# A change to a kernel

A Trainium2 kernel in raw Bass. Each change is traced through the code before it is run; then its result is given, and at the end why.

## The inputs

From the reference program:

~~~python
D_MODEL = 1024
BATCH = 1
SEQ = 1024
DEPTH = 1
MIX_WIDTH = D_MODEL
SB_HEADS = 8
SB_HEAD_DIM = 64
SB_WIDTH = SB_HEADS * SB_HEAD_DIM
SB_SCALE = SB_HEAD_DIM ** -0.5
MLA_HEADS = 4
QK_NOPE = 128
QK_ROPE = 64
V_DIM = 128
Q_LORA = 256
KV_LORA = 128
MLA_WIDTH = MLA_HEADS * V_DIM
MLA_SCALE = (QK_NOPE + QK_ROPE) ** -0.5
ROPE_BASE = 10000.0
IN_COLS = 3 * SB_WIDTH + Q_LORA + KV_LORA + QK_ROPE
D_FF = 4 * D_MODEL
BLOCK_Q = 128
NORM_EPS = 1e-6
_first_inputs = first_inputs
_narrow_inputs = first_inputs
DEPTH_2 = 2
BLOCK = 128
HEAD_DIM = 64
N_HEADS_FOX = 16
N_HEADS_DIL = 16
WIDTH_FOX = N_HEADS_FOX * HEAD_DIM
WIDTH_DIL = N_HEADS_DIL * HEAD_DIM
DIL_PATTERNS = ((128, 1), (512, 4), (2048, 16))
N_HEADS_RET = 4
RET_QK_DIM = 256
RET_V_DIM = 512
RET_CHUNK = 128
ROT_BASE = 10000.0
EPS = 1e-6
NEG = -1e30
N_EVEN = (DEPTH_2 + 1) // 2
N_ODD = DEPTH_2 // 2
EVEN_IN = 4 * WIDTH_FOX + N_HEADS_FOX + 4 * WIDTH_DIL
EVEN_MIX = WIDTH_FOX + WIDTH_DIL
f32 = jnp.float32
def setup_inputs(seed=0):
    out = dict(first_inputs(seed))
    for name, value in second_inputs(seed + 1).items():
        if name != "x":
            out[name + "_2"] = value
    return out
def setup_inputs(seed=0):
    import zlib
    import numpy as np
    out = dict(_drawn_inputs(seed))
    spreads = {}
    factors = {'even_norm_2': 8.0, 'even_b_f_2': 3.947, 'odd_norm_2': 64.0, 'final_norm_2': 7.38}
    for name, (base, spread) in spreads.items():
        noise = np.random.default_rng([zlib.crc32(name.encode()), seed]).standard_normal(out[name].shape)
        drawn = base * np.exp(spread * noise) if base else spread * noise
        out[name] = __import__('jax').numpy.asarray(drawn.astype(out[name].dtype))
    for name, factor in factors.items():
        out[name] = (out[name] * factor).astype(out[name].dtype)
    return out
~~~

## The kernel

This version passes the check below. Parts that the changes do not touch are left out, as marked.

~~~python
from contextlib import ExitStack
import numpy as np
import concourse.bass as bass
from concourse import mybir
ALU = mybir.AluOpType
ACT = mybir.ActivationFunctionType
F32 = mybir.dt.float32
FR = mybir.dt.float32r
BF16 = mybir.dt.bfloat16
I32 = mybir.dt.int32
P = 128
SEQ = 1024
D = 1024
KT = D // P
TT = SEQ // P
HALF = 512
EPS = 1e-6
NEG = -1e30
SB_HEADS, SB_DIM = 8, 64
SB_WIDTH = SB_HEADS * SB_DIM
MLA_HEADS, NOPE, ROPE, V_DIM = 4, 128, 64, 128
Q_LORA, KV_LORA = 256, 128
# ... lines 23 to 29 left out
RET_HEADS, RET_QK, RET_V = 4, 256, 512
# ... lines 31 to 37 left out
    def __init__(self, sem):
        self.sem = sem
        self.base = 0
    def at(self, v):
        return v + self.base
    def close(self, counts):
        self.base += counts
# ... lines 45 to 52 left out
    half = RET_QK // 2
# ... lines 54 to 64 left out
def program(nc, x, positions, attn_norm_g, w_in, q_a_norm_g, w_q_b, kv_a_norm_g, w_kv_b, sb_out_norm_g,
# ... lines 66 to 70 left out
    def allocator(ctx, stage):
        def sb(name, shape, dt=F32):
            return ctx.enter_context(nc.sbuf_tensor(f"{stage}_{name}", shape, dt))
        return sb
    sb0 = allocator(top, "all")
    ps = top.enter_context(nc.psum_tensor("ps", [P, 8, HALF], F32))
# ... lines 77 to 82 left out
    stored = sem("stored")
    squares = sem("squares")
    squares_dve = sem("squares_dve")
    mean_sq = sem("mean_sq")
    ln_done = sem("ln_done")
    root = sem("root")
# ... lines 89 to 91 left out
    hi_done = sem("hi_done")
    lo_done = sem("lo_done")
    w_raw = [sem(f"w_raw{i}") for i in range(5)]
    w_go = sem("w_go")
    w_hi = sem("w_hi")
    w_lo = sem("w_lo")
    w_used = sem("w_used")
    dense_done = sem("dense_done")
    dense_out = sem("dense_out")
# ... lines 101 to 110 left out
    scores_ready = sem("scores_ready")
# ... lines 112 to 117 left out
    av_done = sem("av_done")
# ... lines 119 to 122 left out
    soft_act = sem("soft_act")
# ... lines 124 to 127 left out
    stats_done = sem("stats_done")
# ... lines 129 to 132 left out
    step_dve = sem("step_dve")
# ... lines 134 to 162 left out
    UH = sb0("u_hi", [P, KT, SEQ], FR)
    UL = sb0("u_lo", [P, KT, SEQ], FR)
# ... lines 165 to 168 left out
    ones = sb0("ones", [P, P])
    R = sb0("roots_spread", [P, SEQ])
    small = sb0("small", [P, P])
    LATENTS = (Q_LORA + KV_LORA) // P
    NGAIN = 5 * KT + LATENTS
    gain_cols = small[:, 0:NGAIN]
    sums = small[:, NGAIN:NGAIN + 4 * KT].rearrange("p (a t) -> p a t", t=TT)
# ... lines 176 to 182 left out
    flat = lambda g: g.rearrange("a n -> (a n)")
    one = lambda g: g.rearrange("a k n -> (a k) n")
# ... lines 185 to 189 left out
        def _(act):
            load_exp_and_ln()
        @block.sync
        def _(sp):
            sp.sem_inc(stored.sem, 16)
        @block.vector
        def _(dve):
            for m in h_out:
                dve.sem_inc(m.sem, 16)
            dve.sem_inc(head_out.sem, 1)
            dve.sem_inc(y_out.sem, 1)
        @block.gpsimd
        def _(pool):
            nc.gpsimd.memset(ident[:], 0.0).then_inc(step_pool.sem, 1)
            nc.gpsimd.memset(mask_causal[:], 0.0).then_inc(step_pool.sem, 1)
            nc.gpsimd.memset(mask_strict[:], 0.0).then_inc(step_pool.sem, 1)
            nc.gpsimd.memset(ones[:], 1.0)
            pool.wait_ge(step_pool.sem, step_pool.at(3))
            nc.gpsimd.affine_select(out=ident[:], in_=ident[:], compare_op=ALU.not_equal, fill=1.0, base=0,
                                    pattern=[[-1, P]], channel_multiplier=1).then_inc(step_pool.sem, 1)
            nc.gpsimd.affine_select(out=mask_causal[:], in_=mask_causal[:], compare_op=ALU.is_ge, fill=NEG,
                                    base=0, pattern=[[-1, P]], channel_multiplier=1)
            nc.gpsimd.affine_select(out=mask_strict[:], in_=mask_strict[:], compare_op=ALU.is_gt, fill=NEG,
                                    base=0, pattern=[[-1, P]], channel_multiplier=1)
            pool.wait_ge(step_pool.sem, step_pool.at(4))
            nc.gpsimd.tensor_copy(ident16[:], ident[:]).then_inc(step_pool.sem, 1)
# ... lines 216 to 219 left out
    def rstd_chain_act(act, v, ln, r):
        act.wait_ge(mean_sq.sem, mean_sq.at(1))
        nc.scalar.activation(ln, v, ACT.Ln).then_inc(ln_done.sem, 1)
        act.wait_ge(ln_done.sem, ln_done.at(1))
        nc.scalar.activation(r, ln, ACT.Exp, scale=-0.5).then_inc(root.sem, 1)
# ... lines 225 to 240 left out
    def norm_stage(stage, segments, src=None, resident=None, dest=None, in_place=False, hi=None, lo=None, save=None,
                   ahead=None, opening=True, beside=None):
        ctx = ExitStack()
        sb = allocator(ctx, stage)
# ... lines 245 to 254 left out
        ss, v, ln, r, q = (stat[:, i] for i in range(5))
# ... lines 256 to 260 left out
        block = nc.Block()
# ... lines 262 to 286 left out
            def _(pool):
                if ahead is not None:
                    w, per, unit = ahead
                    w_open_pool(pool, w)
                    for u in range(w.slots):
                        w_split(pool, w, 0, per, u, fresh=True)
                if beside is not None:
                    beside(pool)
# ... lines 295 to 354 left out
            def _(pe):
                if ahead is not None:
                    w_open_pe(pe, ahead[0], opening)
                if turning:
                    for t in range(TT):
                        pe.wait_ge(normed.sem, normed.at(t + 1))
                        for g in range(ng):
                            n = ng * t + g
                            if n >= 4:
                                pe.wait_ge(lo_done.sem, lo_done.at(n - 3))
                            for c, k in enumerate(groups[g]):
                                last = nc.tensor.transpose(ps[:, n % 4, c * P:c * P + P],
                                                           xn[:, t % 2, k * P:k * P + P], ident[:])
                            last.then_inc(turned.sem, 1)
# ... lines 369 to 386 left out
    def turn_norm_stage(stage, segments, hi, lo, src=None, resident=None, save=None, ahead=None, opening=True,
                        beside=None, diagonal=None, more=(), idle=(0, 0)):
        ctx = ExitStack()
        sb = allocator(ctx, stage)
# ... lines 391 to 394 left out
        GT_ = TT // 2
# ... lines 396 to 414 left out
        block = nc.Block()
        with block:
# ... lines 417 to 438 left out
            def _(pool):
                if ahead is not None:
                    w, per, unit = ahead
                    w_open_pool(pool, w)
                    pool.wait_ge(normed.sem, normed.at(TT))
                    for u in range(w.slots):
                        w_split(pool, w, 0, per, u, fresh=True)
                if beside is not None:
                    beside(pool)
# ... lines 448 to 478 left out
            def _(dve):
# ... lines 480 to 512 left out
                def diagonals(g):
                    ss, v, ln, r, q = group_stat(g)
# ... lines 515 to 596 left out
    def turn_act(act, gain, twice=False):
        v, ln = roots[:, 2, :], roots[:, 3, :]
# ... lines 599 to 613 left out
        for half in range(2):
# ... lines 615 to 667 left out
    class Slots:
        def __init__(self, parts):
            self.parts = parts
        def __getitem__(self, at):
# ... lines 672 to 681 stand in the diff
                                          for parts, t in zip((base.raw, base.hi, base.lo) if base else (0, 0, 0),
                                                              (raw, hi, lo)))
    def w_load(sp, w, it, per, u, parts):
        sp.wait_ge(w_lo.sem, w_lo.at(it * per + u + 1))
        for dst, src in parts(w.raw[:, u % w.slots, :]):
            sp.dma_start(dst, src).then_inc(w_raw[u % w.slots].sem, 16)
    def w_open_pool(pool, w):
        pool.sem_inc(w_lo.sem, w.slots)
    def w_open_low(pool):
        pool.sem_inc(w_lo.sem, LOW_UNITS)
    def w_open_pe(pe, w, opening=True):
        pe.sem_inc(w_used.sem, w.slots - (1 if opening else 0))
# ... lines 694 to 697 left out
    def w_split(pool, w, it, per, u, loads=1, fresh=False, narrow=0):
        s = u % w.slots
        uses = per // w.slots
        pool.wait_ge(w_raw[s].sem, w_raw[s].at((it * uses + u // w.slots + 1) * 16 * loads))
        if not fresh:
            pool.wait_ge(w_used.sem, w_used.at(it * per + u + 1))
        pool.sem_inc(w_go.sem, 1)
        raw, hi, lo = w.raw[:, s, :], w.hi[:, s, :], w.lo[:, s, :]
        if u < narrow:
            raw, hi, lo = apart(raw, RET_QK), together(hi, RET_QK), together(lo, RET_QK)
# ... lines 708 to 712 left out
    def w_close(w, rounds, per, opening=True):
# ... lines 714 to 730 left out
    def w_split_all(pool, w, rounds, per, ahead, narrow=0):
# ... lines 732 to 742 left out
    def turn_ident(dst, times):
        for _ in range(times):
            nc.tensor.transpose(dst, ident[:], ident[:])
    def product(dst, lhs, rhs, first, last, opens=False):
# ... lines 747 to 755 left out
    def dense_unit(w, u, dst, half, opens=False):
        tiles = w_tiles(w, u)
# ... lines 758 to 767 left out
    def out_unit(weight):
        rows = weight.rearrange("(k p) n -> p k n", p=P)
# ... lines 770 to 781 left out
    def ret_unit(weight):
        rows = weight.rearrange("(k p) n -> p k n", p=P)
        qk_w, v_w = RET_HEADS * RET_QK, RET_HEADS * RET_V
        def unit(it, u):
            if u < 4:
                a, base = u % 2, qk_w * (u // 2)
                return lambda raw: [(raw.rearrange("p (k c) -> p k c", c=RET_QK),
                                     rows[:, 4 * a:4 * a + 4, bass.ds(it * RET_QK + base, RET_QK)])]
            if u < 8:
                a = u - 4
                return lambda raw: [(raw.rearrange("p (k c) -> p k c", c=RET_V),
                                     rows[:, 2 * a:2 * a + 2, bass.ds(it * RET_V + 2 * qk_w, RET_V)])]
            return cols(weight, it * RET_V + 2 * qk_w + v_w + (u - 8) * P)
# ... lines 795 to 801 stand in the diff
        ND = 2 * per
        KN, QN, VN, RC, RS = (X[:, i, :] for i in range(5))
        NEXT = (KN, QN, VN)
        QHL, KHH, KLO = (sb(name, [P, 2, SEQ], FR) for name in ("q_hi_lo", "k_hi_hi", "k_lo"))
        V = sb("v", [P, 2, TT, P])
# ... lines 807 to 810 left out
        PT = sb("probsT", [P, RING, HALF])
# ... lines 812 to 822 stand in the diff
        O = ps[:, 6, :]
        DENSE = ps[:, 7, :]
        CYCLES = 8
        NCY = CYCLES * rounds
        STEPS = 3 * CYCLES
# ... lines 828 to 838 left out
        def index(long, c):
            if long:
                return 2 * c - 1 if c else 0
            return 2 * c + 2 if c + 1 < NCY else 2 * NCY - 1
# ... lines 843 to 855 left out
        PIECES = [1] * STEPS
        PIECES[2] = PIECES[5] = PIECES[8] = PIECES[20] = 2
        PIECES[9] = PIECES[21] = PIECES[22] = PIECES[23] = 0
# ... lines 859 to 873 left out
        def main(hh):
# ... lines 875 to 880 stand in the diff
            def _(sp):
                sp.dma_start(pos, positions.rearrange("b s -> (b s)").partition_broadcast(P))\
                    .then_inc(step_pos.sem, 16)
                sp.dma_start(rf[:], tables["rope"]).then_inc(step_pos.sem, 16)
                for p in range(1, rounds):
                    for u in range(per):
                        w_load(sp, w, p, per, u, cols(weight, p * P + bases[u]))
                for v, unit in enumerate(low_units + latent_units):
                    w_load(sp, w, rounds + v // per, per, v % per, unit)
            @block.gpsimd
            def _(pool):
                nc.gpsimd.memset(KLO[SB_DIM:P, 0, :].bitcast(F32), 0.0).then_inc(step_pool.sem, 1)
                pool.wait_ge(step_pool.sem, step_pool.at(1))
# ... lines 894 to 911 stand in the diff
                    m = main(hh)
                    n = 2 * (2 * p + hh)
                    pool.wait_ge(dense_out.sem, dense_out.at(ND * p + 2))
# ... lines 915 to 917 left out
                    pool.sem_inc(w_go.sem, 1)
                    nc.gpsimd.tensor_copy(KHH[m, hh, :], KN[m, :]).then_inc(doubled.sem, 1)
# ... lines 920 to 928 left out
                for p in range(1, rounds):
                    split_unit(per * (p + 1))
                    split_keys(p, 0)
                    split_unit(per * (p + 1) + 1)
# ... lines 933 to 941 stand in the diff
                    n, piece = e // 4, e % 4
# ... lines 943 to 945 left out
                    tiles = w_tiles(w, u)
# ... lines 947 to 949 left out
                    if piece == 3:
                        last.then_inc(dense_done.sem, 1)
                def turn_v(p, g):
                    pe.wait_ge(dense_out.sem, dense_out.at(ND * p + ND))
# ... lines 954 to 959 left out
                def scores(long, c):
# ... lines 961 to 965 left out
                        pe.wait_ge(doubled.sem, doubled.at(2 * g + 2))
                    before = c - 2 if long else c - 1
                    if before >= 0:
                        pe.wait_ge(scores_taken.sem, scores_taken.at(index(long, before) + 1))
                    qt = rows_of(long, c)
                    S, at, n = scores_of(long, c), slice(qt * P, qt * P + P), width(long, c)
                    for c0 in range(0, n, HALF):
                        c1 = max(min(c0 + HALF, n), c0 + 2 * P)
# ... lines 974 to 977 left out
                def turn(h):
                    long, c, js = blocks_of(h)
                    if js[0] == 0:
                        pe.wait_ge(probs_ready.sem, probs_ready.at(index(long, c) + 1))
# ... lines 982 to 986 left out
                def weigh(h):
# ... lines 988 to 995 left out
                    for i, j in enumerate(js):
# ... lines 997 to 1002 stand in the diff
# ... lines 1003 to 1008 left out
                for h in range(3 * NCY):
# ... lines 1010 to 1016 left out
                    if h and k != 1:
# ... lines 1018 to 1023 stand in the diff
                        eighth(nxt, e, DENSE)
                    if k == 1:
                        weigh(h - 1)
# ... lines 1027 to 1032 stand in the diff
                    u, half = n // 2, n % 2
# ... lines 1034 to 1040 left out
                    act.wait_ge(dense_done.sem, dense_done.at(ND * p + n + 1))
                    nc.scalar.activation(NEXT[u][:, half * HALF:(half + 1) * HALF], src, ACT.Copy,
                                         scale=SB_DIM ** -0.5 if u == 1 and p < rounds else 1.0)\
                        .then_inc(dense_out.sem, 1)
                def split_of(p, hh, i):
# ... lines 1046 to 1049 left out
                    act.wait_ge(dense_out.sem, dense_out.at(ND * p + 2 + 2 * i))
# ... lines 1051 to 1105 left out
                for h in range(3 * NCY):
# ... lines 1107 to 1125 left out
                    if nxt < rounds:
                        for hh, i in SPLITS.get(s, ()):
# ... lines 1128 to 1136 stand in the diff
                    g = 2 * p + hh
# ... lines 1138 to 1141 left out
                def v_rows(p, g):
                    dve.wait_ge(v_turned.sem, v_turned.at(2 * p + g + 1))
                    nc.vector.tensor_copy(V[:, p % 2, 4 * g:4 * g + 4, :],
                                          DENSE.rearrange("p (t c) -> p t c", c=P)).then_inc(v_out_dve.sem, 1)
                def later(long, c):
# ... lines 1147 to 1153 left out
                    if before >= 0:
                        dve.wait_ge(probs_ready.sem, probs_ready.at(index(long, before) + 1))
# ... lines 1156 to 1158 left out
                    nc.vector.tensor_tensor(r, S, r, ALU.subtract).then_inc(scores_taken.sem, 1)
# ... lines 1160 to 1211 left out
                for h in range(3 * NCY):
# ... lines 1213 to 1224 left out
                    if nxt < rounds:
                        if s == 15:
                            split_lo_of(nxt, 0)
                        if s >= STEPS - 2:
# ... lines 1229 to 1234 stand in the diff
        for n in range(UNITS - per, UNITS):
            w_raw[n % per].close(raw_ready(n))
# ... lines 1237 to 1257 left out
    def even_stage(stage, kinds, rounds, weight, bases, b_f, w, after, X):
        ctx = ExitStack()
        sb = allocator(ctx, stage)
        per = 4
        total = rounds * len(kinds)
        starts = [i * rounds for i in range(len(kinds))]
        QN, KN, VN, GN = (X[:, i, :] for i in range(4))
        NEXT = (QN, KN, VN, GN)
# ... lines 1266 to 1282 left out
        bias = X[:, 6:8, :]
# ... lines 1284 to 1291 left out
        S = [ps[:, 0:2, :].rearrange("p b c -> p (b c)"), ps[:, 2:4, :].rearrange("p b c -> p (b c)")]
        T = [ps[:, 4, :], ps[:, 5, :]]
        O = ps[:, 6, :]
        HALF_BANK = (7, 1, 3, 7, 7, 1, 3, 7)
        ND = 8
# ... lines 1297 to 1299 left out
        first = [0] + ends[:-1]
# ... lines 1301 to 1332 left out
        block = nc.Block()
        with block:
# ... lines 1335 to 1370 left out
            def _(pool):
# ... lines 1372 to 1375 left out
                def split(pair, u):
                    s = u % w.slots
                    pool.wait_ge(w_raw[s].sem, w_raw[s].at((pair * 2 + u // 2 + 1) * 16))
                    pool.wait_ge(dense_done.sem, dense_done.at(ND * pair + 2 * u - 2))
                    pool.sem_inc(w_go.sem, 1)
                    nc.gpsimd.tensor_copy(w.hi[:, s, :], w.raw[:, s, :]).then_inc(w_hi.sem, 1)
                    pool.wait_ge(w_hi.sem, w_hi.at(pair * per + u + 1))
                    nc.gpsimd.tensor_tensor(w.lo[:, s, :], w.raw[:, s, :], w.hi[:, s, :].bitcast(F32),
                                            ALU.subtract).then_inc(w_lo.sem, 1)
# ... lines 1385 to 1918 left out
    def latent_units(q_b, kv_b):
# ... lines 1920 to 1931 left out
        def nope(raw):
# ... lines 1933 to 1942 stand in the diff
        KV_ROOT = r[:, TT:2 * TT]
        QT = Q_LORA // P
# ... lines 1945 to 1950 left out
        def k_cols(h):
            at = slice(h * (NOPE + V_DIM), h * (NOPE + V_DIM) + NOPE)
# ... lines 1953 to 1959 stand in the diff
                JOBS += [("rp", it, half), ("rs", it, half)]
# ... lines 1961 to 1963 left out
        ROPES = [n for n, job in enumerate(JOBS) if job[0] in ("rp", "rs")]
# ... lines 1965 to 1971 stand in the diff
                engine.wait_ge(rot_step.sem, rot_step.at(3 * (i // 2) + i % 2 + 1))
            elif n in ON_ACT:
                engine.wait_ge(dense_out.sem, dense_out.at(ON_ACT.index(n) + 1))
            else:
                engine.wait_ge(part_done.sem, part_done.at(ON_DVE.index(n) + 1))
        def main(hh):
# ... lines 1978 to 1994 stand in the diff
                        last = nc.tensor.matmul(ps[:, SPREAD + t // 4, t % 4 * P:t % 4 * P + P], ones[:],
# ... lines 1996 to 2010 stand in the diff
                    if job == "v":
# ... lines 2012 to 2016 left out
                    else:
                        for k in range(QT):
                            lhs = q_cols(k, j) if job == "qn" else rope_cols(0 if job == "rp" else 1, j, k)
                            last = product(dst, lhs, (CH[:, k, at], CL[:, k, at]), k == 0, k == QT - 1)
# ... lines 2021 to 2032 stand in the diff
                    at = slice(half * HALF, half * HALF + HALF)
                    act.wait_ge(dense_done.sem, dense_done.at(n + 1))
                    if job == "qn":
                        ins = nc.scalar.activation(QN[:, j, at], ps[:, n % BANKS, :], ACT.Copy)
                    else:
                        ins = nc.scalar.activation(V[:, j, :], ps[:, n % BANKS, :], ACT.Copy,
                                                   scale=KV_ROOT[:, j:j + 1])
                    ins.then_inc(dense_out.sem, 1)
                def rope_hi(it):
                    act.wait_ge(rot_step.sem, rot_step.at(6 * it + 6))
                    for hh in range(2):
# ... lines 2044 to 2053 stand in the diff
                        rope_hi(1)
                act.wait_ge(spread_done.sem, spread_done.at(1))
                for half in range(2):
                    nc.scalar.activation(R[:, half * HALF:(half + 1) * HALF], ps[:, SPREAD + half, :], ACT.Copy)\
                        .then_inc(spread_out.sem, 1)
# ... lines 2059 to 2071 stand in the diff
                    at = slice(half * HALF, half * HALF + HALF)
                    n = ROPES[4 * it + 2 * half]
                    b = 6 * it + 3 * half
                    dve.wait_ge(dense_done.sem, dense_done.at(n + 1))
                    nc.vector.tensor_tensor(QR[:, at], ps[:, n % BANKS, :], RC[:, at], ALU.mult)\
                        .then_inc(rot_step.sem, 1)
                    dve.wait_ge(dense_done.sem, dense_done.at(n + 2))
# ... lines 2079 to 2083 left out
                    nc.vector.tensor_tensor(QR[:, at], QR[:, at], TR, ALU.add).then_inc(rot_step.sem, 1)
                def rope_lo(it):
                    for hh in range(2):
                        dve.wait_ge(split_hi.sem, split_hi.at(1 + 2 * it + hh + 1))
                        nc.vector.tensor_tensor(QRP[main(1 - hh), 2 * it + hh, :], QR[main(hh), :],
                                                QRP[main(hh), 2 * it + hh, :].bitcast(F32), ALU.subtract)\
                            .then_inc(split_lo.sem, 1)
# ... lines 2091 to 2100 stand in the diff
                dve.wait_ge(split_hi.sem, split_hi.at(3))
# ... lines 2102 to 2108 left out
                nc.vector.tensor_tensor(KRL, KR[:], KRH.bitcast(F32), ALU.subtract).then_inc(split_lo.sem, 1)
                for n in ON_DVE:
# ... lines 2111 to 2113 left out
                    dve.wait_ge(dense_done.sem, dense_done.at(n + 1))
                    nc.vector.tensor_tensor(KN[:, j, at], ps[:, n % BANKS, :], R[:, at], ALU.mult)\
# ... lines 2116 to 2123 stand in the diff
        spread_out.close(2)
        dense_done.close(len(JOBS))
        dense_out.close(len(ON_ACT))
        part_done.close(len(ON_DVE))
        rot_step.close(12)
# ... lines 2129 to 2141 stand in the diff
        junk, gains = R[:, 0:W], R[:, W:2 * W]
        xn = sb("xn", [P, 2, W])
        sums = sb("sums", [P, 5, TT])
        ss, v, ln, r, q = (sums[:, i, :] for i in range(5))
        SL = ps[:, 0:2, :].rearrange("p b c -> p (b c)")
        SS = ps[:, 2, :]
        T = [ps[:, 3, :], ps[:, 4, :]]
        O = [ps[:, 5, :], ps[:, 6, :]]
        TURN = ps[:, 7, :]
        CYCLES = 4
        NCY = CYCLES * MLA_HEADS
# ... lines 2153 to 2159 left out
        def index(long, c):
            if long:
                return 2 * c - 1 if c else 0
            return 2 * c + 2 if c + 1 < NCY else 2 * NCY - 1
# ... lines 2164 to 2184 left out
        block = nc.Block()
        with block:
            @block.sync
            def _(sp):
                sp.dma_start(bias[:], tables["causal"]).then_inc(table_in.sem, 16)
                sp.dma_start(gains, g_sb.partition_broadcast(P)).then_inc(gain_in.sem, 16)
                of = OM.rearrange("(t p) d -> p t d", p=P)
                for i in range(4):
                    sp.dma_start(x[:, 2 * i:2 * i + 2, :], of[:, 2 * i:2 * i + 2, 0:W]).then_inc(tile_in[i].sem, 16)
# ... lines 2194 to 2417 left out
        raw, hi, lo = w.raw[:, u, :], w.hi[:, u, :], w.lo[:, u, :]
# ... lines 2419 to 2423 left out
    def out_stage(stage, ktiles, weight, residual, X, from_dram, w, ahead, before_loads=None, squared=False, save=None,
                  first_gain=None, following=None, narrow=False):
        ctx = ExitStack()
        sb = allocator(ctx, stage)
        per = ktiles // 2
# ... lines 2429 to 2437 left out
        block = nc.Block()
        with block:
            @block.sync
            def _(sp):
                if first_gain is not None:
                    sp.dma_start(first_gains[:], first_gain.partition_broadcast(P)).then_inc(gain_in.sem, 16)
                w_load_all(sp, w, 2, per, out_unit(weight), ahead)
                if following is not None:
                    sp.wait_ge(w_lo.sem, w_lo.at(2 * per + w.slots))
                    for u in range(w.slots):
                        for dst, src in following(0, u)(w.raw[:, u, :]):
                            sp.dma_start(dst, src).then_inc(w_raw[u].sem, 16)
                if save is not None:
                    rows = save.rearrange("(t p) d -> p t d", p=P)
                    for i in range(4):
                        sp.wait_ge(added.sem, added.at(2 * TT + 2 * i + 2))
                        sp.dma_start(rows[:, 2 * i:2 * i + 2, :], X[:, 2 * i:2 * i + 2, :]).then_inc(saved.sem, 16)
            @block.gpsimd
            def _(pool):
                w_split_all(pool, w, 2, per, ahead)
                if following is not None:
                    pool.wait_ge(w_lo.sem, w_lo.at(2 * per + w.slots))
                    split_following(pool, w, 0, 2 * per, 2 * per + 1, narrow)
# ... lines 2461 to 2545 left out
    def mlp_stage(stage, up, down, h, w, few, save, first_gain, following):
        ctx = ExitStack()
        sb = allocator(ctx, stage)
        GT_ = 4
        rounds = D_FF // (GT_ * P)
        per = 2 * GT_
# ... lines 2552 to 2560 left out
        block = nc.Block()
        with block:
            @block.sync
            def _(sp):
                for u in range(few.slots, w.slots):
                    for dst, src in unit(0, u)(w.raw[:, u, :]):
                        sp.dma_start(dst, src).then_inc(w_raw[u].sem, 16)
                sp.dma_start(first_gains[:], first_gain.partition_broadcast(P)).then_inc(gain_in.sem, 16)
                w_load_all(sp, w, rounds, per, unit, True)
                sp.wait_ge(w_lo.sem, w_lo.at(total + w.slots))
                for u in range(few.slots):
                    for dst, src in following(0, u)(w.raw[:, u, :]):
                        sp.dma_start(dst, src).then_inc(w_raw[u].sem, 16)
                rows = save.rearrange("(t p) d -> p t d", p=P)
                for i in range(4):
                    sp.wait_ge(added.sem, added.at(4 + 16 * (rounds - 1) + TT + 2 * i + 2))
                    sp.dma_start(rows[:, 2 * i:2 * i + 2, :], h[:, 2 * i:2 * i + 2, :]).then_inc(saved.sem, 16)
# ... lines 2578 to 2717 left out
    def retention_stage(stage, weight, w, after, X):
        ctx = ExitStack()
        sb = allocator(ctx, stage)
        per = 12
# ... lines 2722 to 2725 left out
        rows = sb("rows", [P, 2, SEQ])
# ... lines 2727 to 2729 left out
        V = sb("v", [P, TT, RET_V])
# ... lines 2731 to 2738 left out
        S = [ps[:, 0:2, :].rearrange("p b c -> p (b c)"), ps[:, 2:4, :].rearrange("p b c -> p (b c)")]
        block = nc.Block()
        with block:
            @block.sync
            def _(sp):
                sp.dma_start(COS[:], tables["ret_cos"]).then_inc(gain_in.sem, 16)
                sp.dma_start(SIN[:], tables["ret_sin"]).then_inc(gain_in.sem, 16)
                w_load_all(sp, w, RET_HEADS, per, ret_unit(weight), True)
                sp.wait_ge(w_lo.sem, w_lo.at(RET_HEADS * per + w.slots))
                for u in range(w.slots):
                    for dst, src in after(0, u)(w.raw[:, u, :]):
                        sp.dma_start(dst, src).then_inc(w_raw[u].sem, 16)
                sp.wait_ge(stored.sem, stored.at(16 * 2))
                rows_load(sp, ROWS)
# ... lines 2753 to 3020 left out
        stats_done.close(3 * TT * R_)
        newton.close(4 * TT * R_)
# ... lines 3023 to 3031 stand in the diff
    residual = ExitStack()
# ... lines 3033 to 3046 stand in the diff
    KRH, KRL = UL[:, 4, :], UL[:, 5, :]
    mla = ExitStack()
    sbm = allocator(mla, "latent0")
# ... lines 3050 to 3058 stand in the diff
                    hi=UH[:, KT // 2:, :], lo=UL[:, KT // 2:, :], ahead=(w, KT // 2, out_unit(one(w_o))), idle=(10, 14))
    out_stage("wo", KT, one(w_o), x2, X, False, w, True, squared=True, following=mlp_unit(one(w_up), one(w_down)))
    held, w4 = weights_for("mlp", 4, w)
# ... lines 3062 to 3094 left out
~~~

## The check

Each version is built for the chip and then run in the instruction-level simulator with its race detector on. The run must end, and the outputs must be finite and agree with the reference within bounds. A version can fail by a data race, a semaphore race, a deadlock, NaN or inf, wrong values, a read of memory that it has not written, or a refusal by the build. The simulator fills memory that was never written with NaN and refuses most reads of bytes that still belong to an earlier tile.

## Change 1, to the kernel above

~~~diff
--- before.py
+++ after.py
@@ -672,10 +672,10 @@
             rows, s, columns = at
             return self.parts[s][rows, columns]
     class Weights:
-        def __init__(self, sb, slots, base=None):
+        def __init__(self, sb, slots, base=None, sb_raw=None):
             old = base.slots if base else 0
             self.slots = slots
-            raw = sb("w_raw", [P, slots - old, SEQ])
+            raw = (sb_raw or sb)("w_raw", [P, slots - old, SEQ])
             hi = sb("w_hi", [P, slots - old, SEQ], FR)
             lo = sb("w_lo", [P, slots - old, SEQ], FR)
             self.raw, self.hi, self.lo = (Slots((parts.parts if base else []) + [t[:, s, :] for s in range(slots - old)])
@@ -795,7 +795,12 @@
         return unit
     LOW_UNITS = 5
     LATENT_UNITS = 3
-    def stick_stage(stage, rounds, weight, bases, w, low_units, latent_units, latent_kv, X, KR):
+    EARLY = 2
+    LATENT_PIECES = [(0, 0), (1, 0), (0, 1), (1, 1), (2, 0), (2, 1)]
+    def latent_gain(k):
+        return gain_cols[:, 5 * KT + k:5 * KT + k + 1]
+    SUMS_AT = slice(3 * P, 3 * P + 2 * TT)
+    def stick_stage(stage, rounds, weight, bases, w, low_units, latent_units, X, KR, CH, CL, PIECES_OF):
         ctx = ExitStack()
         sb = allocator(ctx, stage)
         per = 3
@@ -812,11 +817,14 @@
         Y = X[:, 7, :].rearrange("p (t c) -> p t c", t=TT)
         rf = sb("rf", [P, 2])
         TMP = sb("rope_part", [P, HALF])
+        SQ = V[:, 0, :, :].rearrange("p t c -> p (t c)")
         ang, turns = ZL[:, 0, :], ZL[:, 1, :]
         A, B = RL[:, 0, :], RL[:, 1, :]
         pos = PL[:, 0, :].bitcast(I32)
         UNITS = per * rounds + LOW_UNITS + LATENT_UNITS
         ROPE_HALVES = range(2 * per, 2 * LOW_UNITS)
+        SUMS_BEFORE = (8, 9)
+        QT = Q_LORA // P
         SL = [ps[:, 0:2, :].rearrange("p b c -> p (b c)"), ps[:, 2:4, :].rearrange("p b c -> p (b c)")]
         SS = ps[:, 4, :]
         T = ps[:, 5, :]
@@ -875,6 +883,15 @@
             return slice(hh * SB_DIM, (hh + 1) * SB_DIM)
         def following(h):
             return h // STEPS + 1
+        def piece_hi(act, k, half):
+            at = slice(half * HALF, half * HALF + HALF)
+            nc.scalar.activation(CH[:, k, at], NEXT[k][:, at], ACT.Copy, scale=latent_gain(k)).then_inc(hi_done.sem, 1)
+        def piece_lo(dve, i, k, half):
+            at = slice(half * HALF, half * HALF + HALF)
+            dve.wait_ge(hi_done.sem, hi_done.at(i + 1))
+            nc.vector.scalar_tensor_tensor(out=CL[:, k, at], in0=NEXT[k][:, at], scalar=latent_gain(k),
+                                           in1=CH[:, k, at].bitcast(F32), op0=ALU.mult, op1=ALU.subtract)\
+                .then_inc(lo_done.sem, 1)
         block = nc.Block()
         with block:
             @block.sync
@@ -894,18 +911,16 @@
                 nc.gpsimd.memset(KLO[0:SB_DIM, 1, :].bitcast(F32), 0.0).then_inc(step_pool.sem, 1)
                 pool.wait_ge(step_pool.sem, step_pool.at(2))
                 done = [per]
-                def split(n, hi, lo):
+                def split_unit(n):
+                    pool.wait_ge(dense_done.sem, dense_done.at(2 * (n - per) + 2))
                     pool.wait_ge(w_raw[n % per].sem, w_raw[n % per].at(raw_ready(n)))
-                    raw = w.raw[:, n % per, :]
+                    raw, hi, lo = w.raw[:, n % per, :], w.hi[:, n % per, :], w.lo[:, n % per, :]
                     pool.sem_inc(w_go.sem, 1)
                     nc.gpsimd.tensor_copy(hi, raw).then_inc(w_hi.sem, 1)
                     done[0] += 1
                     pool.wait_ge(w_hi.sem, w_hi.at(done[0]))
                     nc.gpsimd.tensor_tensor(lo, raw, hi.bitcast(F32), ALU.subtract).then_inc(w_lo.sem, 1)
                     pool.wait_ge(w_lo.sem, w_lo.at(done[0] + w.slots))
-                def split_unit(n):
-                    pool.wait_ge(dense_done.sem, dense_done.at(2 * (n - per) + 2))
-                    split(n, w.hi[:, n % per, :], w.lo[:, n % per, :])
                 def split_keys(p, hh):
                     if p >= rounds:
                         return
@@ -933,9 +948,16 @@
                     split_keys(p, 1)
                     split_unit(per * (p + 1) + 2)
                 first = per * (rounds + 1)
-                for n in (first, first + 1, first + 3, first + 4):
+                for n in (first, first + 1):
                     split_unit(n)
-                split(first + 2, *latent_kv)
+                pool.wait_ge(dense_out.sem, dense_out.at(ND * rounds + ND))
+                pool.wait_ge(av_done.sem, av_done.at(STEPS * (rounds - 1)))
+                for k in range(LATENTS):
+                    if k:
+                        pool.wait_ge(stats_done.sem, stats_done.at(k))
+                    nc.gpsimd.tensor_tensor(SQ, NEXT[k], NEXT[k], ALU.mult).then_inc(squares.sem, 1)
+                for n in (first + 3, first + 4):
+                    split_unit(n)
             @block.tensor
             def _(pe):
                 def eighth(p, e, dst):
@@ -997,6 +1019,13 @@
                         last = nc.tensor.matmul(O[:, at:at + SB_DIM], PT[:, h % RING, i * P:i * P + P],
                                                 V[:, p % 2, j, main(hh)], start=j == 0, stop=j == qt)
                     last.then_inc(av_done.sem, 1)
+                def sums(k):
+                    pe.wait_ge(squares.sem, squares.at(k + 1))
+                    for t in range(TT):
+                        at = SUMS_AT.start + k // QT * TT + t
+                        last = nc.tensor.matmul(SS[:, at:at + 1], SQ[:, t * P:t * P + P], ones[:, 0:1],
+                                                start=k in (0, QT), stop=k in (QT - 1, QT))
+                    last.then_inc(stats_done.sem, 1)
                 for e in range(4 * ND):
                     eighth(0, e, ps[:, e // 4, :])
                 pe.wait_ge(dense_out.sem, dense_out.at(ND))
@@ -1018,6 +1047,8 @@
                         weigh(h - 1)
                     for e in eighths_at(h):
                         if e % 4 == 0:
+                            if nxt == rounds and e // 4 in SUMS_BEFORE:
+                                sums(SUMS_BEFORE.index(e // 4))
                             pe.wait_ge(dense_out.sem, dense_out.at(ND * nxt + e // 4))
                             if e == 0:
                                 pe.wait_ge(v_out_dve.sem, v_out_dve.at(2 * nxt))
@@ -1027,6 +1058,8 @@
                     if nxt < rounds and h % STEPS >= STEPS - 2:
                         turn_v(nxt, h % STEPS - (STEPS - 2))
                 weigh(3 * NCY - 1)
+                sums(QT)
+                turn_ident(DENSE[:, 0:P], 8)
             @block.scalar
             def _(act):
                 def take_half(p, n, src):
@@ -1128,9 +1161,11 @@
                             split_of(nxt, hh, i)
                     if s == 3 and h >= STEPS:
                         store(h // STEPS - 1)
+                act.wait_ge(dense_done.sem, dense_done.at(ND * rounds + 2 * LOW_UNITS))
+                for k, half in PIECES_OF[:EARLY]:
+                    piece_hi(act, k, half)
                 rows_out(NCY - 1)
                 store(rounds - 1)
-                act.wait_ge(stored.sem, stored.at(32 * rounds))
             @block.vector
             def _(dve):
                 def split_lo_of(p, hh):
@@ -1229,6 +1264,9 @@
                             v_rows(nxt, s - (STEPS - 2))
                         if s == STEPS - 1:
                             split_lo_of(nxt, 1)
+                for i, (k, half) in enumerate(PIECES_OF[:EARLY]):
+                    piece_lo(dve, i, k, half)
+        squares.close(LATENTS)
         w_lo.close(UNITS + w.slots)
         w_used.close(w.slots)
         w_hi.close(UNITS)
@@ -1933,10 +1971,9 @@
             v = raw.rearrange("p (k h c) -> p k h c", k=2, c=NOPE)
             return [(v[:, k, :, :], of[:, k, :, 0:NOPE]) for k in range(2)]
         return [lambda raw: [(raw, kv_b)], rope, nope]
-    def heads_stage(stage, C, CH, CL, rope_w, nope_w, kv_w, KR, RC, RS, QR, TR, QN, KN, QRP, KRH, KRL, V):
+    def heads_stage(stage, C, CH, CL, rope_w, nope_w, kv_raw, kv_w, KR, RC, RS, QR, TR, QN, KN, QRP, KRH, KRL, V):
         ctx = ExitStack()
         sb = allocator(ctx, stage)
-        SQ = sb("squares", [P, LATENTS, SEQ])
         stat = sb("stat", [P, 3, 2 * TT])
         v, ln, q = (stat[:, i, :] for i in range(3))
         r = latent_roots
@@ -1953,7 +1990,7 @@
             return tuple(W_[:, at] for W_ in kv_w)
         def v_cols(W_):
             return W_.rearrange("p (h c) -> p h c", c=NOPE + V_DIM)[:, :, NOPE:]
-        PIECES = [(0, 0), (1, 0), (0, 1), (1, 1), (2, 0), (2, 1)]
+        PIECES = LATENT_PIECES
         JOBS = []
         for it in range(2):
             for half in range(2):
@@ -1965,7 +2002,7 @@
         ON_ACT = [n for n, job in enumerate(JOBS) if job[0] in ("qn", "v")]
         ON_DVE = [n for n, job in enumerate(JOBS) if job[0] == "kn"]
         BANKS = 5
-        SPREAD, SUMS = 5, 7
+        SPREAD, SUMS = 5, ps[:, 4, SUMS_AT]
         def wait_taken(engine, n):
             if n in ROPES:
                 i = ROPES.index(n)
@@ -1978,17 +2015,15 @@
             return slice(hh * ROPE, (hh + 1) * ROPE)
         block = nc.Block()
         with block:
+            @block.gpsimd
+            def _(pool):
+                pool.wait_ge(w_raw[(LOW_UNITS + 3 * SB_HEADS // 2) % 3].sem, w_raw[(LOW_UNITS + 3 * SB_HEADS // 2) % 3].at(0))
+                pool.sem_inc(w_go.sem, 1)
+                nc.gpsimd.tensor_copy(kv_w[0], kv_raw).then_inc(w_hi.sem, 1)
+                pool.wait_ge(w_hi.sem, w_hi.at(0))
+                nc.gpsimd.tensor_tensor(kv_w[1], kv_raw, kv_w[0].bitcast(F32), ALU.subtract).then_inc(w_lo.sem, 1)
             @block.tensor
             def _(pe):
-                def sums_of_squares():
-                    pe.wait_ge(squares.sem, squares.at(LATENTS))
-                    for s, tiles in enumerate((range(QT), range(QT, LATENTS))):
-                        for t in range(TT):
-                            for k in tiles:
-                                last = nc.tensor.matmul(ps[:, SUMS, s * TT + t:s * TT + t + 1],
-                                                        SQ[:, k, t * P:t * P + P], ones[:, 0:1],
-                                                        start=k == tiles[0], stop=k == tiles[-1])
-                    last.then_inc(stats_done.sem, 1)
                 def spread():
                     pe.wait_ge(turn_scaled.sem, turn_scaled.at(TT))
                     for t in range(TT):
@@ -1996,15 +2031,16 @@
                                                 R[:, t * P:t * P + P], start=True, stop=True)
                     last.then_inc(spread_done.sem, 1)
                 for n, (job, j, half) in enumerate(JOBS):
-                    if n == 4:
-                        sums_of_squares()
                     if n == ON_DVE[0]:
                         spread()
+                    if n == BANKS - 1:
+                        pe.wait_ge(mean_sq.sem, mean_sq.at(1))
                     if n >= BANKS:
                         wait_taken(pe, n - BANKS)
                     dst = ps[:, n % BANKS, :]
                     at = slice(half * HALF, half * HALF + HALF)
                     if job in ("kn", "v"):
+                        pe.wait_ge(w_lo.sem, w_lo.at(0))
                         pe.wait_ge(lo_done.sem, lo_done.at(len(PIECES)))
                     else:
                         pe.wait_ge(lo_done.sem, lo_done.at(2 * half + 2))
@@ -2021,12 +2057,11 @@
                     last.then_inc(dense_done.sem, 1)
             @block.scalar
             def _(act):
-                for k, half in PIECES:
+                for k, half in PIECES[EARLY:]:
                     at = slice(half * HALF, half * HALF + HALF)
-                    nc.scalar.activation(CH[:, k, at], C[:, k, at], ACT.Copy,
-                                         scale=gain_cols[:, 5 * KT + k:5 * KT + k + 1]).then_inc(hi_done.sem, 1)
-                for k in range(LATENTS):
-                    nc.scalar.activation(SQ[:, k, :], C[:, k, :], ACT.Square).then_inc(squares.sem, 1)
+                    nc.scalar.activation(CH[:, k, at], C[:, k, at], ACT.Copy, scale=latent_gain(k))\
+                        .then_inc(hi_done.sem, 1)
+                rstd_chain_act(act, v, ln, r)
                 nc.scalar.activation(KRH, KR[:], ACT.Copy).then_inc(split_hi.sem, 1)
                 def take(n):
                     job, j, half = JOBS[n]
@@ -2044,10 +2079,6 @@
                         nc.scalar.activation(QRP[main(hh), 2 * it + hh, :], QR[main(hh), :], ACT.Copy)\
                             .then_inc(split_hi.sem, 1)
                 rope_hi(0)
-                act.wait_ge(mean_sq.sem, mean_sq.at(1))
-                nc.scalar.activation(ln, v, ACT.Ln).then_inc(ln_done.sem, 1)
-                act.wait_ge(ln_done.sem, ln_done.at(1))
-                nc.scalar.activation(r, ln, ACT.Exp, scale=-0.5).then_inc(root.sem, 1)
                 for i, n in enumerate(ON_ACT[:2 * MLA_HEADS]):
                     take(n)
                     if i == 2:
@@ -2059,13 +2090,18 @@
                 act.wait_ge(newton.sem, newton.at(4))
                 for n in ON_ACT[2 * MLA_HEADS:]:
                     take(n)
+                act.wait_ge(stored.sem, stored.at(0))
             @block.vector
             def _(dve):
-                for i, (k, half) in enumerate(PIECES):
+                dve.wait_ge(stats_done.sem, stats_done.at(LATENTS))
+                nc.vector.tensor_scalar(v[:, 0:TT], SUMS[:, 0:TT], 1.0 / Q_LORA, EPS, ALU.mult, ALU.add)
+                nc.vector.tensor_scalar(v[:, TT:2 * TT], SUMS[:, TT:2 * TT], 1.0 / KV_LORA, EPS, ALU.mult,
+                                        ALU.add).then_inc(mean_sq.sem, 1)
+                for i, (k, half) in enumerate(PIECES[EARLY:]):
                     at = slice(half * HALF, half * HALF + HALF)
-                    dve.wait_ge(hi_done.sem, hi_done.at(i + 1))
+                    dve.wait_ge(hi_done.sem, hi_done.at(EARLY + i + 1))
                     nc.vector.scalar_tensor_tensor(out=CL[:, k, at], in0=C[:, k, at],
-                                                   scalar=gain_cols[:, 5 * KT + k:5 * KT + k + 1],
+                                                   scalar=latent_gain(k),
                                                    in1=CH[:, k, at].bitcast(F32), op0=ALU.mult, op1=ALU.subtract)\
                         .then_inc(lo_done.sem, 1)
                 def rope(it, half):
@@ -2091,10 +2127,6 @@
                 rope(0, 0)
                 rope(0, 1)
                 rope_lo(0)
-                dve.wait_ge(stats_done.sem, stats_done.at(1))
-                nc.vector.tensor_scalar(v[:, 0:TT], ps[:, SUMS, 0:TT], 1.0 / Q_LORA, EPS, ALU.mult, ALU.add)
-                nc.vector.tensor_scalar(v[:, TT:2 * TT], ps[:, SUMS, TT:2 * TT], 1.0 / KV_LORA, EPS, ALU.mult,
-                                        ALU.add).then_inc(mean_sq.sem, 1)
                 rstd_chain_dve(dve, v, r, q)
                 nc.vector.tensor_scalar(Q_SCALE, r[:, 0:TT], MLA_SCALE, None, ALU.mult)
                 nc.vector.tensor_scalar(NEG_Q_SCALE, r[:, 0:TT], -MLA_SCALE, None, ALU.mult)
@@ -2116,8 +2148,7 @@
                         .then_inc(part_done.sem, 1)
         hi_done.close(len(PIECES))
         lo_done.close(len(PIECES))
-        squares.close(LATENTS)
-        stats_done.close(1)
+        stats_done.close(LATENTS)
         rstd_close()
         turn_scaled.close(TT)
         spread_done.close(1)
@@ -2129,13 +2160,12 @@
         split_hi.close(5)
         split_lo.close(5)
         ctx.close()
-    def latent_stage(stage, QN, KN, QRP, KRH, KRL, V, rows, x, g_sb):
+    def latent_stage(stage, QN, KN, QRP, KRH, KRL, V, rows, x, g_sb, bias):
         ctx = ExitStack()
         sb = allocator(ctx, stage)
         PL, PS = sb("probs_long", [P, 2, SEQ]), sb("probs_short", [P, 2, HALF])
         RING = 3
         PT = sb("probsT", [P, RING, HALF])
-        bias = sb("bias", [P, SEQ])
         stat = sb("stat", [P, 4, MLA_HEADS * TT])
         top_, nb, tot, inv = (stat[:, i, :] for i in range(4))
         W = SB_WIDTH
@@ -3023,9 +3053,9 @@
         stored.close(16 * R_)
         rows_close()
         ctx.close()
-    def weights_for(stage, slots, base=None):
+    def weights_for(stage, slots, base=None, raw_ctx=None):
         ctx = ExitStack()
-        return ctx, Weights(allocator(ctx, stage), slots, base)
+        return ctx, Weights(allocator(ctx, stage), slots, base, raw_ctx and allocator(raw_ctx, stage))
     bases = [SB_WIDTH, 0, 2 * SB_WIDTH]
     even_bases = [[i * WIDTH for i in range(4)], [DIL_BASE + i * WIDTH for i in range(4)]]
     kept, few = weights_for("kept", 2)
@@ -3033,14 +3063,16 @@
     X = residual.enter_context(nc.sbuf_tensor("residual_1", [P, TT, D], F32))
     rope_rows = ExitStack()
     KR = rope_rows.enter_context(nc.sbuf_tensor("k_rope", [P, SEQ], F32))
-    held, w = weights_for("sb", 3, few)
+    held, w = weights_for("sb", 3, few, rope_rows)
     turn_norm_stage("n1", [(0, D, flat(attn_norm_g))], src=x2, hi=UH, lo=UL, ahead=(w, 3, pair_unit(one(w_in), bases)),
                opening=False, more=((D, flat(mlp_norm_g)), (D, final_norm_g), (D, flat(even_norm)), (D, flat(odd_norm)),
                      (Q_LORA, flat(q_a_norm_g)), (KV_LORA, flat(kv_a_norm_g))))
     latent_kv = UH[:, LATENTS, :], UL[:, LATENTS, :]
+    CH, CL = UH[:, 0:LATENTS, :], UL[:, 0:LATENTS, :]
     stick_stage("sb", SB_HEADS // 2, one(w_in), bases, w, low_rank_units(one(w_in)),
-                latent_units(one(w_q_b), one(w_kv_b)), latent_kv, X, KR)
+                latent_units(one(w_q_b), one(w_kv_b)), X, KR, CH, CL, LATENT_PIECES)
     held.close()
+    kv_raw = w.raw[:, 2, :]
     w = few
     RC, RS, QR, TR = (X[:, i, :] for i in range(3, 7))
     QRP = UH[:, KT // 2:, :]
@@ -3050,9 +3082,9 @@
     QN = sbm("qn", [P, MLA_HEADS, SEQ])
     KN = sbm("kn", [P, MLA_HEADS, SEQ])
     V = sbm("v", [P, TT, MLA_HEADS * V_DIM])
-    heads_stage("heads", X[:, 0:LATENTS, :], UH[:, 0:LATENTS, :], UL[:, 0:LATENTS, :], (w.hi[:, 0, :], w.lo[:, 0, :]),
-                (w.hi[:, 1, :], w.lo[:, 1, :]), latent_kv, KR, RC, RS, QR, TR[:, 0:HALF], QN, KN, QRP, KRH, KRL, V)
-    latent_stage("mla", QN, KN, QRP, KRH, KRL, V, X[:, :, SB_WIDTH:], X[:, :, 0:SB_WIDTH], flat(sb_out_norm_g))
+    heads_stage("heads", X[:, 0:LATENTS, :], CH, CL, (w.hi[:, 0, :], w.lo[:, 0, :]),
+                (w.hi[:, 1, :], w.lo[:, 1, :]), kv_raw, latent_kv, KR, RC, RS, QR, TR[:, 0:HALF], QN, KN, QRP, KRH, KRL, V)
+    latent_stage("mla", QN, KN, QRP, KRH, KRL, V, X[:, :, SB_WIDTH:], X[:, :, 0:SB_WIDTH], flat(sb_out_norm_g), KR)
     mla.close()
     rope_rows.close()
     turn_norm_stage("no", [(0, SB_WIDTH, flat(mla_out_norm_g))], resident=X[:, :, SB_WIDTH:],
~~~

### Trace

1. Hunks in order.
- `Weights` takes `sb_raw`, so raw slot 2 can live in another context.
- Constants `EARLY = 2`, `LATENT_PIECES`, `latent_gain`, `SUMS_AT` = columns 384:400.
- `stick_stage` gains CH, CL, `PIECES_OF`; `SQ` becomes V slot 0; `SUMS_BEFORE = (8, 9)`.
- `piece_hi` and `piece_lo` write CH/CL and count hi_done/lo_done.
- Pool splits units 15 and 16, squares the three latents (squares, stats_done), then splits 18 and 19.
- PE `sums(k)` writes bank 4, columns 384:400; a closing `turn_ident` writes bank 7.
- ACT and DVE run two early pieces; the final wait on `stored` leaves the stage.
- `heads_stage` loses its SQ tile and sums, gains a Pool split of the kv unit, reads SUMS from bank 4, and moves rstd earlier.
- `latent_stage` takes `bias` as KR; the driver keeps raw slot 2 in `rope_rows`.

2. Does raw slot 2 outlive `held`? With `few` at two slots, `slots - old` is 1, so part 2 is the new tile, 4 KiB per partition. It is entered in `rope_rows` after KR; hi and lo go in `held`, and `held.close()` comes first. `kv_raw = w.raw[:, 2, :]` is still allocated until `rope_rows.close()`. That order is nested, so it closes. The SQ tile removed from heads is 12 KiB, and `bias` moves onto KR, so no space sum is at risk.

3. Do the unit counts balance? UNITS = 12 + 5 + 3 = 20, and `first` = 15. The kv unit is 17, slot 2; (5 + 12) % 3 = 2 names the same slot. Its load waits `w_lo.at(18)`, which is 3 opening counts plus units 0..14, so slot 2 is free. Unit 18 waits at(19) after unit 15, and unit 19 at(20) after unit 16. Stick now ends with w_lo at 3 + 19 = 22 and `close(23)` makes at(0) need the heads split; w_hi works alike at 20. The PE wait `w_lo.at(0)` before "kn" and "v" jobs therefore orders kv hi/lo. Closed by the Pool line `.then_inc(w_lo.sem, 1)` in heads.

4. Could Pool and PE deadlock? Pool's `split_unit(15)` and `(16)` wait dense_done 26 and 28 (low halves 1 and 3). Pool then waits dense_out 24 + 6 = 30 and av_done 72. PE reaches `sums(0)` before half 8, past both. Pool squares latent 1 after stats_done 1, PE consumes it before half 9, Pool squares latent 2 after stats_done 2, and PE consumes that after the last weigh. Splits 18 and 19 wait dense_done 32 and 34 (low halves 7 and 9), which need nothing further from Pool. No cycle.

5. Is SQ free? V slot 0 belongs to rounds 0 and 2; round 3 uses slot 1. The av_done(72) wait ends all weighs of rounds 0..2, and `v_rows` runs only for `nxt < rounds`. The rewrite of SQ waits `stats_done.at(k)`. Closes.

6. Early pieces: CH and CL overlay UH and UL tiles 0..2, which dense products read. ACT waits `dense_done.at(ND * rounds + 2 * LOW_UNITS)` = 34, the last dense half. PE had waited dense_out 24 + 9 before that half, so the NEXT halves for (0,0) and (1,0) are also ordered. DVE waits hi_done 1 and 2, and heads continues with `EARLY + i + 1`. The closes of 6 are right.

7. `sums(k)` by hand, with QT = 2. The lines are `for t in range(TT):` and `start=k in (0, QT), stop=k in (QT - 1, QT)`, targets columns `384 + k // QT * 8 + t`. 
- k = 0: eight matmuls, columns 384..391, all with start. 
- k = 1: the same eight columns without start, expected to add. 
- k = 2: columns 392..399, all with start, each complete alone.

The removed code ran k inside t, so each column's group closed before the next start in the bank.

8. What happens to the written bits? The Trainium skill, on its PSUM page, says a first matmul clears the bits of the whole 2 KiB bank on the quadrants it writes, not merely of its own columns, and a later matmul without the flag overwrites where the bit is clear. The output spans 128 partitions, so all four quadrants. After k = 0, t = 0 only column 384 is marked; t = 1 clears that and marks 385; after t = 7 only 391 is marked. Then k = 1, t = 0 finds 384 clear and overwrites. The same holds for t = 1..6. At t = 7 the bit of 391 is still set unless a short-score matmul with its own start has come in between (`SS = ps[:, 4, :]` is the same bank, and the score lines are left out). So columns 384..390, tokens 0..895, hold only the second latent tile's sum of squares.

9. Does a later line repair it? k = 2 writes other columns; its starts clear bits, not data. Heads reads `SUMS[:, 0:TT]` and scales by `1.0 / Q_LORA`, 256 columns, with only 128 columns' squares in it. For latents of similar size v is about half, so the q root is about 1.41 times too large. `Q_SCALE` and `NEG_Q_SCALE` come from that root, so the MLA scores are scaled wrongly for seven of eight query tiles. The values are finite, and the sum is positive.

10. Does bank 4 race with short scores? `sums` waits only for squares, not for `scores_taken`, while DVE reads SS in `nc.vector.tensor_tensor(r, S, r, ALU.subtract)`. The widths and issue places of the shorts near halves 8 and 9 are left out (`rows_of`, `width`, `eighths_at`). A byte overlap needs a 512-wide short then; a same-bank overlap is possible without one. Open, not certain.

11. Does `turn_ident(DENSE[:, 0:P], 8)` race with the reader of half 9 in DENSE? PE has no printed dense_out wait for 34 before it. `weigh(3 * NCY - 1)` may order it through the engine that copies probabilities, but those lines are left out. Open.

12. Heads' own use of bank 4: n = 4 is the first job in it, and `if n == BANKS - 1` waits mean_sq 1, which follows both DVE reads. Closes. `stored` is now waited at the end of heads; its source Y is X tile 7, and heads uses X tiles 0..6. KR as bias is loaded in the stage after heads' last KR read. Closes.

13. Weighing: step 8 holds on every schedule once `start` clears a bank, and by the PSUM page's rule leads to finite wrong query scaling. Steps 10 and 11 could stop the run earlier as a race, but rest on unprinted lines. The forecast is wrong values from the lost first q-latent sum of squares.

Verdict before the run: it gives wrong values (chance of passing: 20 in 100).

### Result

The version failed with a data race.

~~~text
PsumBankConflict: PSUM bank conflict (core 0): Activation READ(ps) and the earlier PE WRITE(ps) both use PSUM bank 4, partitions 0-31, and nothing orders them: the earlier instruction is PE instruction #1657 and engine Activation is only synchronized with PE instructions through #1647.
Prior Instruction I-2608 :  PE Matmult out=[dt.float32@ps_set+2433:[[4096, 128], [1, 1]]] in=[dt.float32@all_ones_set:[[128, 128], [1, 1]], dt.float32@sb_v_set+128:[[2048, 128], [1, 128]]] start_tensor_calc=True stop_tensor_calc=False tile_size=(128, 128) tile_position=(0, 0) 
Current Instruction I-3736 : ACT Activation wait:S[scores_ready]>=63 out=[dt.float32@sb_soft_short_set:[[512, 128], [1, 256]]] in=[dt.float32@ps_set+2048:[[4096, 128], [1, 256]], 0, 1, 0] func=ActivationFunctionType.Abs  update:S[soft_act]++1
~~~

## Trying a fix

Step 10 found it: 2433 - 2048 is column 385, so PE #1657 is `sums(0)`, t = 1; Activation still reads `SS` columns 0..255 after `scores_ready` 63, knowing PE only through #1647. Steps 8 and 11 name two more faults, certain and possible, mended here too.

~~~diff
--- before.py
+++ after.py
@@ -824,5 +824,4 @@
         UNITS = per * rounds + LOW_UNITS + LATENT_UNITS
         ROPE_HALVES = range(2 * per, 2 * LOW_UNITS)
-        SUMS_BEFORE = (8, 9)
         QT = Q_LORA // P
         SL = [ps[:, 0:2, :].rearrange("p b c -> p (b c)"), ps[:, 2:4, :].rearrange("p b c -> p (b c)")]
@@ -1025,5 +1024,5 @@
                         at = SUMS_AT.start + k // QT * TT + t
                         last = nc.tensor.matmul(SS[:, at:at + 1], SQ[:, t * P:t * P + P], ones[:, 0:1],
-                                                start=k in (0, QT), stop=k in (QT - 1, QT))
+                                                start=k == 0 and t == 0, stop=k in (QT - 1, QT))
                     last.then_inc(stats_done.sem, 1)
                 for e in range(4 * ND):
@@ -1048,6 +1047,4 @@
                     for e in eighths_at(h):
                         if e % 4 == 0:
-                            if nxt == rounds and e // 4 in SUMS_BEFORE:
-                                sums(SUMS_BEFORE.index(e // 4))
                             pe.wait_ge(dense_out.sem, dense_out.at(ND * nxt + e // 4))
                             if e == 0:
@@ -1059,5 +1056,8 @@
                         turn_v(nxt, h % STEPS - (STEPS - 2))
                 weigh(3 * NCY - 1)
-                sums(QT)
+                pe.wait_ge(scores_taken.sem, scores_taken.at(2 * NCY))
+                for k in range(LATENTS):
+                    sums(k)
+                pe.wait_ge(dense_out.sem, dense_out.at(ND * rounds + 2 * LOW_UNITS))
                 turn_ident(DENSE[:, 0:P], 8)
             @block.scalar
~~~

After `scores_taken` 64 no score reader of bank 4 remains and no score matmul can clear its bits. One start clears the bank; later columns overwrite, and k = 1 adds. Pool and PE still alternate through `squares` and `stats_done`, and splits 18 and 19 feed only the next stage. The new `dense_out` wait assumes 34 counts, which left-out lines likely supply; otherwise it deadlocks. A further hidden fault in the heads stage is the other risk. Chance of passing: 77 in 100.

The patched version stopped with an error in the simulator.

~~~text
RuntimeError: I-2730: start=False matmul into ps outside an open accumulation group in that PSUM bank (none started, already stopped, or the data belongs to another group): missing start=True?
~~~

### A second try, on top of the first

The bank conflict is gone, but the first patch fell short: its own flags are refused. The message names only I-2730, a `start=False` matmul into `ps` outside an open group. The patch opened one group at k = 0, t = 0 and asked columns 385 to 399 to borrow it. Moreover `stop` at k = 1, t = 0 already ends a group, yet k = 1, t = 1 and all of k = 2 still came with `start=False`. Which of these I-2730 is, the message does not tell. Here each column gets its own start and stop, both q squares inside one t, as in the removed code. That takes two squares tiles at once: V slot 0, and slot 1, which is free once `av_done` reaches 96. The sums then raise `stats_done` twice, not three times.

~~~diff
--- before.py
+++ after.py
@@ -818,5 +818,5 @@
         rf = sb("rf", [P, 2])
         TMP = sb("rope_part", [P, HALF])
-        SQ = V[:, 0, :, :].rearrange("p t c -> p (t c)")
+        SQ = [V[:, i, :, :].rearrange("p t c -> p (t c)") for i in range(2)]
         ang, turns = ZL[:, 0, :], ZL[:, 1, :]
         A, B = RL[:, 0, :], RL[:, 1, :]
@@ -953,7 +953,9 @@
                 pool.wait_ge(av_done.sem, av_done.at(STEPS * (rounds - 1)))
                 for k in range(LATENTS):
-                    if k:
-                        pool.wait_ge(stats_done.sem, stats_done.at(k))
-                    nc.gpsimd.tensor_tensor(SQ, NEXT[k], NEXT[k], ALU.mult).then_inc(squares.sem, 1)
+                    if k == 1:
+                        pool.wait_ge(av_done.sem, av_done.at(STEPS * rounds))
+                    if k == QT:
+                        pool.wait_ge(stats_done.sem, stats_done.at(1))
+                    nc.gpsimd.tensor_tensor(SQ[k % 2], NEXT[k], NEXT[k], ALU.mult).then_inc(squares.sem, 1)
                 for n in (first + 3, first + 4):
                     split_unit(n)
@@ -1019,10 +1021,11 @@
                                                 V[:, p % 2, j, main(hh)], start=j == 0, stop=j == qt)
                     last.then_inc(av_done.sem, 1)
-                def sums(k):
-                    pe.wait_ge(squares.sem, squares.at(k + 1))
+                def sums(tiles):
+                    pe.wait_ge(squares.sem, squares.at(tiles[-1] + 1))
                     for t in range(TT):
-                        at = SUMS_AT.start + k // QT * TT + t
-                        last = nc.tensor.matmul(SS[:, at:at + 1], SQ[:, t * P:t * P + P], ones[:, 0:1],
-                                                start=k == 0 and t == 0, stop=k in (QT - 1, QT))
+                        at = SUMS_AT.start + tiles[0] // QT * TT + t
+                        for k in tiles:
+                            last = nc.tensor.matmul(SS[:, at:at + 1], SQ[k % 2][:, t * P:t * P + P], ones[:, 0:1],
+                                                    start=k == tiles[0], stop=k == tiles[-1])
                     last.then_inc(stats_done.sem, 1)
                 for e in range(4 * ND):
@@ -1057,6 +1060,6 @@
                 weigh(3 * NCY - 1)
                 pe.wait_ge(scores_taken.sem, scores_taken.at(2 * NCY))
-                for k in range(LATENTS):
-                    sums(k)
+                sums(range(QT))
+                sums(range(QT, LATENTS))
                 pe.wait_ge(dense_out.sem, dense_out.at(ND * rounds + 2 * LOW_UNITS))
                 turn_ident(DENSE[:, 0:P], 8)
@@ -2094,5 +2097,5 @@
             @block.vector
             def _(dve):
-                dve.wait_ge(stats_done.sem, stats_done.at(LATENTS))
+                dve.wait_ge(stats_done.sem, stats_done.at(2))
                 nc.vector.tensor_scalar(v[:, 0:TT], SUMS[:, 0:TT], 1.0 / Q_LORA, EPS, ALU.mult, ALU.add)
                 nc.vector.tensor_scalar(v[:, TT:2 * TT], SUMS[:, TT:2 * TT], 1.0 / KV_LORA, EPS, ALU.mult,
@@ -2149,5 +2152,5 @@
         hi_done.close(len(PIECES))
         lo_done.close(len(PIECES))
-        stats_done.close(LATENTS)
+        stats_done.close(2)
         rstd_close()
         turn_scaled.close(TT)
~~~

Every column's group now opens and closes before the next start, so no bit is lost and no group is borrowed. Slot 1 is rewritten after the last weigh, slot 0 after `stats_done` 1; neither waits on anything that needs Pool's later splits. Counts are 3 for `squares` and 2 for `stats_done`. The run stopped before the heads stage, so a fault there, or the assumed 34 of `dense_out`, may still show. Chance of passing: 78 in 100.

The patched version passed the check.

The pass confirms that the bank 4 conflict and the refused flags are gone; the patched version was not run on a chip. It cures the race but orders more than needed: all sums, and the squares of latents 1 and 2, now follow the last weigh, so no sum is issued inside the step loop any more. The second try's "both q squares inside one t" is one form, not a need: separate columns per latent, added later, would do with one squares tile. Its "no bit is lost" holds only for open groups: each start still clears the bits of the closed columns, though not their data. The `dense_out` wait for 34 guessed at left-out lines and was not tested alone. The first try's claim that `scores_taken` 64 also follows ACT's reads of bank 4 rests on left-out lines too.

## Why change 1 failed

A PSUM bank is guarded by bank and quadrant, not by bytes: the Trainium skill's PSUM page says a TensorE write and a ScalarE read there at once raise `PSUM_COLLISION` and return wrong data. Before the change the sums had bank 7 in the heads stage, away from the short scores. The second rule, enforced by the simulator, is that a matmul without start, and without `skip_group_check`, must not fall outside an open accumulation group in that PSUM bank. The written bits alone would allow the first try's flags, since a column whose bit is clear is overwritten.

The trace in hindsight. Step 10 reached the place and left it "Open, not certain". It named only DVE's subtract as reader and missed ACT, which also reads the short scores. It noted that a same-bank overlap needs no shared byte and that `sums` does not wait for `scores_taken`, yet did not follow the waits behind `squares`. The printed Pool waits behind `squares` (`dense_out` 30, `av_done` 72) do not reach a read of the newest short tile, and `scores` waits only for the previous one.

Step 13 then ranked a values fault above a race that stops the run earlier. Step 8's reasoning agrees with the PSUM page, but no run tested the change's own flags: the first stopped at the race, and the second refused a matmul under the first try's flags. The patched version closes each column's group before the next start, so its pass does not show which failure the old flags would have given.

To carry over. When a change puts new matmuls into spare columns of a PSUM bank that other engines read or write, check each of their accesses to the same quadrants of that bank, and find the wait that orders it before or after the matmuls, because disjoint columns do not separate the accesses.
